# A change to a kernel

A Trainium2 kernel in raw Bass. Each change is traced through the code before it is run; then its result is given, and at the end why.

## The inputs

From the reference program:

~~~python
D_MODEL = 1024
BATCH = 1
SEQ = 1024
DEPTH = 2
GLA_HEADS = 4
GLA_DK = 64
GLA_DV = 128
GLA_GATE_RANK = 16
GLA_TAU = 16.0
GLA_CHUNK = 64
MLA_HEADS = 4
MLA_NOPE = 128
MLA_ROPE = 64
MLA_V = 128
MLA_Q_RANK = 256
MLA_KV_RANK = 128
ROPE_THETA = 10000.0
ATTN_BLOCK = 128
D_GLA = GLA_HEADS * GLA_DV
D_MLA = MLA_HEADS * MLA_V
D_MIX = D_GLA + D_MLA
D_FF = 4 * D_MODEL
N_MOD = 6
RMS_EPS = 1e-6
IN_SIZES = (GLA_HEADS * GLA_DK, GLA_HEADS * GLA_DK, D_GLA, D_GLA, GLA_GATE_RANK,
            MLA_Q_RANK, MLA_KV_RANK, MLA_ROPE)
D_IN = sum(IN_SIZES)
DEPTH_2 = 1
HEAD_DIM = 64
D_ATTN = D_MODEL // 2
N_HEADS = D_ATTN // HEAD_DIM
DILATED_GROUPS = ((128, 1), (512, 4), (2048, 16))
N_GROUPS = len(DILATED_GROUPS)
N_QKV = 3 * N_GROUPS * N_HEADS * HEAD_DIM
D_HYENA = D_MODEL // 2
HYENA_ORDER = 2
FILTER_EMB = 33
FILTER_WIDTH = 64
DECAY_TARGET = 1e-2
FAST_DECAY_PCT = 0.3
SLOW_DECAY_PCT = 1.5
N_IN = N_QKV + D_ATTN + 3 * D_HYENA + D_HYENA + 2 * D_MODEL
LN_EPS = 1e-5
def setup_inputs(seed=0):
    out = dict(first_inputs(seed))
    for name, value in second_inputs(seed + 1).items():
        if name != "x":
            out[name + "_2"] = value
    return out
def setup_inputs(seed=0):
    import zlib
    import numpy as np
    out = dict(_drawn_inputs(seed))
    spreads = {}
    factors = {'gla_out_norm': 7.305,
     'q_a_norm': 8.0,
     'kv_a_norm': 8.0,
     'q_norm_nope': 8.0,
     'k_norm_nope': 8.0,
     'q_norm_rope': 8.0,
     'k_norm_rope': 8.0,
     'b_ada_2': 54.908,
     'b_in_2': 64.0,
     'conv_b_2': 64.0,
     'filt_freq_2': 13.216,
     'filt_bias_2': 25.211,
     'w_proj_attn_2': 10.452,
     'b_out_2': 64.0,
     'ln_b_2': 5.907,
     'filt_b2_2': 2.941,
     'filt_b3_2': 4.241}
    for name, (base, spread) in spreads.items():
        noise = np.random.default_rng([zlib.crc32(name.encode()), seed]).standard_normal(out[name].shape)
        drawn = base * np.exp(spread * noise) if base else spread * noise
        out[name] = __import__('jax').numpy.asarray(drawn.astype(out[name].dtype))
    for name, factor in factors.items():
        out[name] = (out[name] * factor).astype(out[name].dtype)
    return out
~~~

## The kernel

This version passes the check below. Parts that the changes do not touch are left out, as marked.

~~~python
import math
from contextlib import ExitStack
from dataclasses import dataclass
import numpy as np
import concourse.bass as bass
from concourse import mybir
from concourse.alu_op_type import AluOpType as ALU
F = mybir.dt.float32
R = mybir.dt.float32r
I32 = mybir.dt.int32
U8 = mybir.dt.uint8
ACT = mybir.ActivationFunctionType
AX = mybir.AxisListType
P = 128
HP = 64
S = 1024
# ... lines 17 to 29 left out
HALF = (slice(0, HS), slice(HS, S))
# ... lines 31 to 34 left out
    at = 0
# ... lines 36 to 61 left out
class Signal:
    every = []
    def __init__(self, sem):
        self.sem, self.n, self.at = sem, 0, {}
        Signal.every.append(self)
    def next(self, *event, by=1):
        self.n += by
        self.at[event] = self.n
        return self.sem, by
    def __getitem__(self, event):
        event = event if isinstance(event, tuple) else (event,)
# ... lines 73 to 84 left out
def in_order(*parts):
    live = [[next(p), i, p] for i, p in enumerate(parts)]
    while live:
        first = min(live, key=lambda x: x[:2])
        first[0] = next(first[2], None)
        if first[0] is None:
            live.remove(first)
TILE = 11.3
# ... lines 93 to 100 left out
def first_tile(at, step=2.4):
    return lambda k: at + step * k
def second_tile(at, step=2.4):
# ... lines 104 to 122 left out
def mlp_at(l, q):
    return norm_at(l, 1) + FIRST + TILE * q
def mlp_end(l, q):
    return mlp_at(l, 0) + 18.4 if q == 0 else mlp_at(l, q + 1)
SECOND = mlp_at(1, 64)
# ... lines 128 to 148 left out
    return HYENA + ORDER * o + SPECTRUM * (2 * m + cs)
def inverse_at(o, par, j):
    return HYENA + ORDER * o + 8 * SPECTRUM + 0.5 + TILE / 2 * (4 * par + j)
# ... lines 152 to 163 stand in the diff
    plan = [(("dft", cs, m), filter_tick(cs, m, 0)) for cs in range(2) for m in range(4)]
    for l in range(DEPTH):
        plan += [(("win", l, m), win_at(l, i) if i != 1 else win_at(l, 0) + 18.4) for i, m in enumerate(WIN_ORDER)]
        plan += [(("wout", l, part, m), wout_at(l, part, 2 * m)) for part in range(2) for m in range(4)]
        for g in range(4):
            plan += [(("up", l, g * 8 + m), mlp_at(l, 16 * g + m) if g or m != 1 else mlp_end(l, 0)) for m in range(8)]
            plan += [(("down", l, g * 8 + m), mlp_at(l, 16 * g + 8 + m)) for m in range(8)]
    plan += [(("win2", tile), project_at(p) if p != 1 else project_end(0, 1)) for p, tile in enumerate(PROJECTED)]
    plan += [(("win2", 36 + n), rest_at(n)) for n in range(20)]
    for o in range(2):
# ... lines 174 to 180 stand in the diff
    q += [(0, j, gla_at(0, 0) + 20 + 5.4 * (j - 16)) for j in range(16, 48)]
    q += [(1, j, mlp_at(0, j) + 4) for j in range(48)]
    q += [(2, j, mlp_at(1, 2 * j) + 4) for j in range(24)]
    return q
WEIGHTS = weight_plan()
TILE_OF = {}
# ... lines 187 to 189 left out
class Memory:
    def __init__(self, nc, top):
# ... lines 192 to 194 left out
        self.X = sb(top, "X", [P, 8, S])
# ... lines 196 to 201 left out
        self.ident, self.ones, self.onesbd, self.rotm = (self.const[:, i, :] for i in range(4))
# ... lines 203 to 207 left out
        self.rstat = sb(top, "rstat", [P, 24])
# ... lines 209 to 234 left out
        with ExitStack() as mix:
# ... lines 236 to 243 left out
            with ExitStack() as c:
                hi, lo = sb(c, "hi1", [P, 8, S], R), sb(c, "lo1", [P, 8, S], R)
# ... lines 246 to 272 left out
        with ExitStack() as c:
            hi, lo = sb(c, "hi2", [P, 8, S], R), sb(c, "lo2", [P, 8, S], R)
            with ExitStack() as c2:
                zq, rs = sb(c2, "zq2", [P, 4, S]), sb(c2, "rs2", [P, S])
# ... lines 277 to 321 left out
def build(nc, D, out):
    Signal.every.clear()
    top = ExitStack()
    with top:
        m = Memory(nc, top)
        def signal(name):
            return Signal(top.enter_context(nc.semaphore(name)))
        PS, X, raw, WH, WL, QK, VT = m.PS, m.X, m.raw, m.WH, m.WL, m.QK, m.VT
        ident, ones, vecs, mod, mod1 = m.ident, m.ones, m.vecs, m.mod, m.mod1
        bank = [PS[:, b, :] for b in range(8)]
        MODS = [mod[:, 0:48], mod[:, 48:96], mod[:, 96:120]]
        t_eps, t_ln_eps = m.col[:, 0:1], m.col[:, 1:2]
        def vc(name, i=0, rows=slice(0, P)):
            c = VCOLS[name] + i
            return vecs[rows, c:c + 1]
# ... lines 337 to 344 left out
        W_HI, W_LO, W_MM = signal("weights_high"), signal("weights_low"), signal("weights_multiplied")
        ADA_IN = [signal("ada_loaded_0"), signal("ada_loaded_1")]
        ADA_DOT, ADA_OK = signal("ada_dotted"), signal("modulation_ready")
# ... lines 348 to 358 left out
        NO_PE, NO_ACT, NO_DVE = signal("norm_pe"), signal("norm_act"), signal("norm_dve")
# ... lines 360 to 362 left out
        GL_PE, GL_ACT, GL_DVE = signal("gla_pe"), signal("gla_act"), signal("gla_dve")
        GL_WG, GL_POOL = signal("gla_gate_loaded"), signal("gla_pool")
        ML_PE, ML_ACT, ML_DVE = signal("mla_pe"), signal("mla_act"), signal("mla_dve")
        ML_W, ML_WKV, ML_ROPE = signal("mla_query_loaded"), signal("mla_key_value_loaded"), signal("mla_rope_loaded")
# ... lines 367 to 373 stand in the diff
        HY_PE, HY_ACT, HY_DVE = signal("hyena_pe"), signal("hyena_act"), signal("hyena_dve")
        W_TABLE, FBIAS_IN = signal("table_low"), signal("filter_bias_loaded")
        CB_IN = [signal("spectrum_loaded_0"), signal("spectrum_loaded_1")]
        R_IN = [signal("gates_loaded_0"), signal("gates_loaded_1")]
        MG_PE, MG_ACT, MG_DVE = signal("merge_pe"), signal("merge_act"), signal("merge_dve")
        XB_IN, XB2_IN = signal("x_back"), [signal("x_back_2_0"), signal("x_back_2_1")]
        FO_ACT, FO_DVE = signal("wout2_act"), signal("wout2_dve")
        FN_ACT, FN_DVE, OUT = signal("final_act"), signal("final_dve"), signal("out_stored")
        SPARE = m.const[:, :, :].rearrange("p a b -> p (a b)")
        def spare_pe(pe, b, n, x=SPARE):
            for _ in range(n):
                pe.matmul(bank[b], x[:, 0:P], x, start=True, stop=True)
        def spare_norm_pe(pe, l, part):
# ... lines 387 to 389 left out
            elif l:
                pe.wait_ge(*UP_DVE["x", 0, 3, 6])
            else:
                pe.wait_ge(*FI_DVE["sum", (1, 3), 1])
# ... lines 394 to 449 left out
        def ada_pool(pool):
# ... lines 451 to 508 left out
        def setup_pool(pool):
            yield 0.0
            pool.memset(m.ft[:, 0, :], 1.0).then_inc(*FE_POOL.next("ones"))
# ... lines 512 to 679 left out
        def filters_pool(pool):
            for cs, nt, at in FILTER_TICKS:
                yield FILTERS + 12 + at + 3
                pool.wait_ge(*FI_ACT["high", (cs, nt, 1)])
                pool.tensor_tensor(m.hl[:, nt, 1, :], m.ft[:, (2 * nt + 1) % 4, :], m.hh[:, nt, 1, :].bitcast(F),
                                   ALU.subtract).then_inc(*FI_POOL.next("low", (cs, nt, 1)))
# ... lines 686 to 818 left out
                dve.tensor_tensor(y, y, t, ALU.mult).then_inc(*NO_DVE.next("rs", l, part, hf))
# ... lines 820 to 872 left out
        def gemm_by_halves_pe(pe, j, at, hi, lo, b, free, step=1.4):
# ... lines 874 to 885 left out
        def gemm_pe(pe, j, at, hi, lo, b, first, free, step=1.4):
# ... lines 887 to 901 left out
        def half_done(j, hf):
            return W_MM[j] if hf else W_MM[j, "first half"]
# ... lines 904 to 912 left out
            def free(hf):
                if i > 1:
                    pe.wait_ge(*WI_ACT["evac", l, WIN_ORDER[i - 1 if i > 2 else 0], hf])
                elif l:
                    pe.wait_ge(*UP_DVE["x", 0, 3, 6 + i])
                else:
                    pe.wait_ge(*FI_DVE["sum", (1, 3), 1])
# ... lines 920 to 1294 left out
                    dve.tensor_tensor(x, x, m.vf[:, hd, HALF[hf]], ALU.mult).then_inc(*GL_DVE.next("gated", l, 2 * pr + hd, hf))
# ... lines 1296 to 1794 left out
        def mlp_tiles_pe(pe, l, tiles):
            hi, lo = m.norm2[:2]
            for q in tiles:
                g, up, n, j = mlp_key(l, q)
                at = first_tile(mlp_at(l, 0)) if q == 0 else second_tile(mlp_at(l, 0)) if q == 1 else mlp_at(l, q)
                def first(k, hf):
# ... lines 1801 to 1804 left out
                def free(hf):
                    if q > 1:
                        pe.wait_ge(*mlp_left(l, q - 2, hf))
                    elif q == 0:
                        pe.wait_ge(*WO_DVE["x", l, 7])
                    elif hf:
                        pe.wait_ge(*bank_left(l, mla_units(l)[0][0][-1]))
                    else:
                        pe.wait_ge(*AT_ACT["turned", l, 3, 3])
# ... lines 1814 to 1844 left out
        def mlp_dve(dve, l):
            for q in range(64):
# ... lines 1847 to 1849 left out
                if up:
# ... lines 1851 to 1857 left out
                    for hf in range(2):
                        yield at + 0.6 + 0.3 * hf
                        dve.wait_ge(*UP_ACT["high", l, g, n, hf])
                        dve.tensor_tensor(m.al[:, n, HALF[hf]], m.rl[:, hf, :], m.ah[:, n, HALF[hf]].bitcast(F),
                                          ALU.subtract).then_inc(*UP_DVE.next("low", l, g, n, hf))
# ... lines 1863 to 1866 left out
                dve.wait_ge(*(UP_DVE["x", l, g - 1, n] if g else WO_DVE["x", l, n]))
                for hf in range(2):
                    if l and q == 63:
                        yield at + 0.2 - (0 if hf else TILE / 2)
                    dve.wait_ge(*half_done(j, hf))
# ... lines 1872 to 1875 left out
                for hf in range(2 if g == 3 and l == 0 and 0 < n < 7 else 0):
                    yield at + 0.6 + 0.3 * hf
                    acc = m.rl[:, hf, :]
                    dve.wait_ge(*UP_ACT["square", l, n, hf])
                    if n > 1:
                        dve.wait_ge(*UP_DVE["squares", l, n - 1, hf])
                    dve.tensor_tensor(acc, acc, m.sq1[:, :], ALU.add).then_inc(*UP_DVE.next("squares", l, n, hf))
# ... lines 1883 to 1894 left out
        LAYER = [Layer(SECOND, [m.Yb[:, i, :] for i in range(4)] + [m.X2[:, i, :] for i in range(4)], m.cond[:, :], halves_of_rl,
                       m.adab[:, 0, :], m.adab[:, 1, :], m.lmean[:, :], m.lrs[:, :], [m.ltmp[:, i, :] for i in range(2)], 4),
# ... lines 1897 to 1914 stand in the diff
                yield L.at + 0.1 + 2.9 * hf
                pe.wait_ge(*LS_DVE["sums", w, 7, hf])
                if hf == 0:
                    pe.wait_ge(*LS_ACT["shift", w])
                pe.matmul(bank[L.bank + hf], ones[:, :], L.sums[:, HALF[hf]], start=True, stop=True).then_inc(
# ... lines 1920 to 1941 stand in the diff
                act.activation(L.square if n else L.squares, L.d[n], ACT.Square, bias=0.0).then_inc(
# ... lines 1943 to 1964 stand in the diff
                act.activation(y, y, ACT.Exp, bias=0.0, scale=-0.5).then_inc(*ACT_OWN.next())
                act.wait_ge(*ACT_OWN.now())
                act.activation(a, y, ACT.Square, bias=0.0).then_inc(*LS_ACT.next("again", w, hf))
        def layer_dve(dve, w):
            L = LAYER[w]
# ... lines 1970 to 1999 stand in the diff
                    dve.tensor_tensor(L.squares[:, cs], L.squares[:, cs], L.square[:, cs], ALU.add).then_inc(
                        *LS_DVE.next("squares", *event))
        def layer_stats_dve(dve, w):
# ... lines 2003 to 2016 stand in the diff
                dve.wait_ge(*DVE_OWN.now())
# ... lines 2018 to 2035 stand in the diff
            for i in range(8):
                yield SECOND + 0.2 * i
                sp.wait_ge(*UP_DVE["x", 1, 3, i])
                sp.dma_start(D["sp_x"][i], X[:, i, :]).then_inc(*X_SAVED.next(2, by=16))
        def second_dve(dve):
# ... lines 2041 to 2049 stand in the diff
                dve.wait_ge(*LS_DVE["centred", 0, 0, hf])
                if hf == 0:
                    dve.wait_ge(*ADA_OK[2, 24])
                d = L.d[0][:, HALF[hf]]
                dve.scalar_tensor_tensor(out=d, in0=d, scalar=mod1[:, 0:1], in1=L.rs[:, HALF[hf]], op0=ALU.mult,
                                         op1=ALU.mult).then_inc(*NO_DVE.next("scaled", 2, 0, hf))
            for i in range(1, 9):
# ... lines 2057 to 2063 stand in the diff
                                             op1=ALU.mult).then_inc(*NO_DVE.next("scaled", 2, i))
                b = i - 1
                for hf in range(1 if b else 2):
                    yield SECOND + (7.0 if b + hf == 0 else 9.0 if b == 0 else 11 + CENTRED * (i - 1))
                    cs, event = (slice(0, S), (2, b)) if b else (HALF[hf], (2, b, hf))
                    dve.wait_ge(*NO_ACT["high", event])
                    dve.scalar_tensor_tensor(out=m.lo3[:, b, cs], in0=L.d[b][:, cs], scalar=m2[:, b:b + 1],
                                             in1=m.hi3[:, b, cs].bitcast(F), op0=ALU.add, op1=ALU.subtract).then_inc(
                        *NO_DVE.next("low", *event))
                NO_DVE.at["low", 2, b] = NO_DVE.n
        def second_act(act):
            d = LAYER[0].d
            for hf in range(2):
                yield SECOND + 6.9 + 1.5 * hf
                act.wait_ge(*NO_DVE["scaled", 2, 0, hf])
                act.activation(m.hi3[:, 0, HALF[hf]], d[0][:, HALF[hf]], ACT.Identity, bias=m2[:, 0:1]).then_inc(
                    *NO_ACT.next("high", (2, 0, hf)))
            for i in range(1, 8):
                yield SECOND + 10.7 + CENTRED * (i - 1)
                act.wait_ge(*NO_DVE["scaled", 2, i])
                act.activation(m.hi3[:, i, :], d[i], ACT.Identity, bias=m2[:, i:i + 1]).then_inc(*NO_ACT.next("high", (2, i)))
# ... lines 2085 to 2098 left out
        def project_tiles_pe(pe, tiles):
            for p in tiles:
                def first(k, hf):
                    pe.wait_ge(*(NO_DVE["low", 2, k] if k else NO_DVE["low", 2, 0, hf]))
                def free(hf):
                    if p > 1:
                        pe.wait_ge(*PJ_ACT[p - 1 if p > 2 else 0, hf])
                    else:
                        pe.wait_ge(*UP_DVE["x", 1, 3, 6 + p])
# ... lines 2108 to 2312 left out
                    dve.tensor_tensor(MB[q], MB[q], DN, ALU.subtract).then_inc(*DA_DVE.next("less", u, q))
# ... lines 2314 to 2404 left out
                def free(hf):
                    if n > 1:
                        pe.wait_ge(*(RE_ACT["padded", n - 2, hf] if 4 <= n - 2 < 16 else RE_DVE["gated", n - 2, hf]))
                    elif n:
                        pe.wait_ge(*DA_DVE["scored", BLOCKS - 2])
                    else:
                        pe.wait_ge(*PJ_ACT[51, hf])
# ... lines 2412 to 2576 left out
                        dve.tensor_tensor(m.zc[:, cs, 1, :], a, b, ALU.subtract).then_inc(*HY_DVE.next("sum", o, mt, cs))
        def product_at(o, mt):
            return spectrum_end(o, mt, 1) + (5 if mt == 3 else 2)
        def product_pool(pool):
            for o in range(2):
                for mt in range(4):
                    n = 4 * o + mt
                    yield product_at(*((o, mt - 2) if mt > 1 else (0, mt + 2))) + 10 if n > 1 else HYENA - 0.2
                    if n > 1:
                        pool.wait_ge(*HY_DVE["multiplied", (o, mt - 2) if mt > 1 else (0, mt + 2)])
                    else:
                        for i in range(2):
                            pool.wait_ge(*FS_OUT[i][1, 3])
                        pool.wait_ge(*W_MM[TILE_OF["win2", 55][0]])
                    pool.dma_start(m.cb[:, mt % 2], D["sp_c"][o, mt]).then_inc(*CB_IN[mt % 2].next(n, by=16))
# ... lines 2592 to 2629 left out
        def inverse_act(act):
            for o in range(2):
                for par in range(2):
                    for j in range(4):
                        for k8 in (j, 4 + j):
                            yield spread_inverse_at(o, par, j) + 0.7 * (k8 > 3) - 0.7
                            act.wait_ge(*HY_DVE["product", (o, j)])
                            if par:
                                act.wait_ge(*W_MM[idft_tile(o, 0, j)])
                            else:
                                act.wait_ge(*W_MM[TILE_OF["dft", 1, 3][1 + o], k8])
                            act.activation(m.zh[:, k8, :], m.Yf[:, k8, par, :], ACT.Copy).then_inc(
                                *HY_ACT.next("spread", o, par, k8))
        def spread_inverse_dve(dve):
            for o in range(2):
                for par in range(2):
                    for j in range(4):
                        for k8 in (j, 4 + j):
                            yield (inverse_at(o, 0, 0) - 7.7 if par + j == 0 else spread_inverse_at(o, par, j)) + 0.1 * (k8 > 3)
                            dve.wait_ge(*HY_ACT["spread", o, par, k8])
                            dve.tensor_tensor(m.zl[:, k8, :], m.Yf[:, k8, par, :], m.zh[:, k8, :].bitcast(F),
                                              ALU.subtract).then_inc(*HY_DVE.next("spread", o, par, k8))
        def inverse_dve(dve):
            for o in range(2):
                for par in range(2):
                    for ct in range(4):
                        yield inverse_at(o, par, 4) + 0.75 * ct
                        zp = X[:, ct, par::2]
                        gp = X[:, 4 + ct, par::2] if o == 0 else X2[:, ct, par::2]
                        if ct == 0:
                            dve.wait_ge(*W_MM[idft_tile(o, par, 3)])
                            dve.wait_ge(*RE_DVE["gate", 19, 1])
                        dve.tensor_tensor(zp, bank[inverse_bank(o, par, ct)], gp, ALU.mult).then_inc(
                            *HY_DVE.next("filtered", o, par, ct))
        def inverse_pe(pe):
            for o in range(2):
                for par in range(2):
                    for j in range(4):
                        t = idft_tile(o, par, j)
                        wh, wl = weight_tile(t, 2)
# ... lines 2670 to 2703 left out
        def merge_act(act):
# ... lines 2705 to 2721 left out
        def merged_parts(i):
            return (m.hi5, m.lo5) if i < 4 else (m.hi4, m.lo4)
        def merged_act(act):
            for i in range(8):
                yield merged_at(i)
                act.wait_ge(*MG_DVE["merged", i])
                if i < 4:
                    act.wait_ge(*HY_DVE["filtered", 1, 1, 3])
                    act.wait_ge(*W_MM[idft_tile(1, 1, 3)])
                else:
                    act.wait_ge(*W_MM[TILE_OF["proj", 7][0]])
                act.activation(merged_parts(i)[0][:, i, :], X[:, i, :], ACT.Copy).then_inc(*MG_ACT.next("high", 1, i))
        def merge_pe(pe):
            for mt in range(8):
                j = TILE_OF["proj", mt][0]
                wh, wl = weight_tile(j)
# ... lines 2738 to 2752 left out
                mm.then_inc(*W_MM.next(j))
        def merge_dve(dve):
            for i in range(8):
                yield MERGE + (-4 + 0.9 * i if i < 4 else 3.2 + 1.2 * (i - 4))
                dve.wait_ge(*MG_ACT["high", 0, i])
                dve.tensor_tensor(m.lo4[:, i, :], Yb[:, i, :] if i < 4 else X[:, i - 4, :], m.hi4[:, i, :].bitcast(F),
                                  ALU.subtract).then_inc(*MG_DVE.next("low", 0, i))
            for mt in range(8):
                yield proj_at(mt + 1) + 0.2
                b0 = 4 * ((mt + 1) % 2)
                dve.wait_ge(*W_MM[TILE_OF["proj", mt][0]])
# ... lines 2764 to 2768 left out
                dve.wait_ge(*MG_DVE["gated", mt, 1])
                dve.tensor_tensor(X[:, mt, :], R_SLOT[mt % 2][:, 0, :], R_SLOT[mt % 2][:, 1, :], ALU.add).then_inc(
                    *MG_DVE.next("merged", mt))
        def merged_dve(dve):
            for i in range(8):
                hi, lo = merged_parts(i)
                yield merged_at(i) + 1
                dve.wait_ge(*MG_ACT["high", 1, i])
                if i < 4:
                    dve.wait_ge(*MG_DVE["low", 0, 3])
                dve.tensor_tensor(lo[:, i, :], X[:, i, :], hi[:, i, :].bitcast(F), ALU.subtract).then_inc(
                    *MG_DVE.next("low", 1, i))
        def wout2_sp(sp):
            for i in range(8):
                yield merged_at(i) + 2
                if i == 0:
                    sp.wait_ge(*X_SAVED[2])
# ... lines 2786 to 2867 stand in the diff
        def sp_program(sp):
            in_order(weights_sp(sp), setup_sp(sp), filter_spectra_sp(sp), rope_sp(sp), *per_layer(win_sp, sp),
                     *per_layer(gla_sp, sp), *per_layer(mla_sp, sp), *per_layer(wout_sp, sp),
# ... lines 2871 to 2877 left out
        def pe_program(pe):
            in_order(setup_pe(pe), filters_pe(pe), filter_spectra_pe(pe), *norms(norm_pe, pe), *norms(spare_norm_pe, pe), *[win_tile_pe(pe, l, 0) for l in range(DEPTH)], *per_layer(win_pe, pe),
                     *per_layer(win_values_pe, pe), *per_layer(gla_decays_pe, pe), *per_layer(gla_levels_pe, pe),
# ... lines 2881 to 2887 stand in the diff
                     *per_layer(gla_decays_dve, dve), *per_layer(gla_levels_dve, dve), *per_layer(gla_states_dve, dve), *per_layer(gla_exponents_dve, dve),
# ... lines 2889 to 2895 stand in the diff
                     *per_layer(gla_decays_act, act), *per_layer(gla_outputs_act, act), *per_layer(gla_squares_act, act),
# ... lines 2897 to 2905 stand in the diff
            program(COUNT)
        for s in Signal.every:
# ... lines 2908 to 2916 left out
    part, power = np.frexp(table)
# ... lines 2918 to 3027 left out
    d["wout2"] = tiles(x["w_out_2"][0])
# ... lines 3029 to 3050 left out
~~~

## The check

Each version is built for the chip and then run in the instruction-level simulator with its race detector on. The run must end, and the outputs must be finite and agree with the reference within bounds. A version can fail by a data race, a semaphore race, a deadlock, NaN or inf, wrong values, a read of memory that it has not written, or a refusal by the build. The simulator fills memory that was never written with NaN and refuses most reads of bytes that still belong to an earlier tile.

## Change 1, to the kernel above

~~~diff
--- before.py
+++ after.py
@@ -152,12 +152,11 @@
 MERGE = inverse_at(1, 1, 4)
 def proj_at(m):
     return MERGE + 0.3 + TILE * m
-def wout2_at(n):
-    return proj_at(8) + 0.5 + TILE * n
-FINAL = wout2_at(8)
-def shifted_at(w, n):
-    end = wout2_at(n + 1) if w else mlp_at(1, 57 + n)
-    return end + (8 if n == 0 else 2.5)
+def wout2_at(hf, n):
+    return proj_at(8) + 0.5 + TILE / 2 * (8 * hf + n)
+FINAL = wout2_at(2, 0)
+def shifted_at(n):
+    return mlp_at(1, 57 + n) + (8 if n == 0 else 2.5)
 PROJECTED = [t for u in range(12) for t in (4 * (u % 3) + u // 3, 12 + 4 * (u % 3) + u // 3, 24 + 4 * (u % 3) + u // 3, 56 + u)]
 PROJECTED += range(68, 72)
 def weight_plan():
@@ -174,7 +173,7 @@
         plan += [(("dft", cs, m), spectrum_at(o, m, cs)) for m in range(4) for cs in range(2)]
         plan += [(("idft", 4 * par + j), inverse_at(o, par, j)) for par in range(2) for j in range(4)]
     plan += [(("proj", m), proj_at(m)) for m in range(8)]
-    plan += [(("wout2", m), wout2_at(m)) for m in range(8)]
+    plan += [(("wout2", n), wout2_at(hf, n)) for hf in range(2) for n in range(8)]
     return plan
 def ada_plan():
     q = [(0, 8 * (j % 2) + j // 2, FILTERS + (28 + 4 * j if j < 6 else 70 + 3.8 * (j - 6))) for j in range(16)]
@@ -367,7 +366,7 @@
         AT_PE, AT_ACT, AT_DVE = signal("attend_pe"), signal("attend_act"), signal("attend_dve")
         WO_ACT, WO_DVE = signal("wout_act"), signal("wout_dve")
         UP_ACT, UP_DVE = signal("mlp_act"), signal("mlp_dve")
-        LS_PE, LS_ACT, LS_DVE = signal("ln_pe"), signal("ln_act"), signal("ln_dve")
+        LS_PE, LS_ACT, LS_DVE, LS_POOL = signal("ln_pe"), signal("ln_act"), signal("ln_dve"), signal("ln_pool")
         DI_IN, PJ_ACT, GH_OUT = signal("dist_loaded"), signal("project_act"), [signal("gate_stored_0"), signal("gate_stored_1")]
         DA_PE, DA_ACT, DA_DVE = signal("dilated_pe"), signal("dilated_act"), signal("dilated_dve")
         RE_ACT, RE_DVE = signal("rest_act"), signal("rest_dve")
@@ -1897,18 +1896,16 @@
                  Layer(FINAL, [X[:, i, :] for i in range(8)], m.X2[:, 0, :], m.X2[:, 1, :], m.X2[:, 2, :], m.X2[:, 3, :],
                        m.fmean[:, :], m.frs[:, :], [m.ftmp[:, i, :] for i in range(2)], 0)]
         def layer_input(e, w, n, hf):
-            e.wait_ge(*(FO_DVE["x", n, hf] if w else UP_DVE["x", 1, 3, n, hf]))
-        def last_less(w, hf):
-            return FO_DVE["x", 7, hf] if w else LS_DVE["less", 0, 7, hf]
+            e.wait_ge(*UP_DVE["x", 1, 3, n, hf])
         def two_banks(b):
             return PS[:, b:b + 2, :]
         def layer_pe(pe, w):
             L = LAYER[w]
-            yield shifted_at(w, 0) - 5
+            yield shifted_at(0) - 5
             for hf in range(2):
                 layer_input(pe, w, 0, hf)
                 if hf == 0:
-                    pe.wait_ge(*(MG_DVE["gated", 7, 1] if w else NO_DVE["rs", 1, 1]))
+                    pe.wait_ge(*NO_DVE["rs", 1, 1])
                 mm = pe.matmul(bank[L.bank + hf], ones[:, :], X[:, 0, HALF[hf]], start=True, stop=True)
             mm.then_inc(*LS_PE.next("shift", w))
             for hf in range(2):
@@ -1920,22 +1917,19 @@
                     *LS_PE.next("sum", w, hf))
                 yield L.at + 1.1 + 2.9 * hf
                 pe.wait_ge(*LS_DVE["squares", w, 7, hf])
-                if w == 0:
-                    pe.wait_ge(*AT_ACT[("out" if hf else "exp"), 1, 3, 4])
+                pe.wait_ge(*AT_ACT[("out" if hf else "exp"), 1, 3, 4])
                 pe.matmul(bank[L.bank + 2 + hf], ones[:, :], L.squares[:, HALF[hf]], start=True, stop=True).then_inc(
                     *LS_PE.next("squares", w, hf))
-            if w == 0:
-                pe.wait_ge(*UP_DVE["x", 1, 3, 6])
-                spare_pe(pe, 0, 4)
+            pe.wait_ge(*UP_DVE["x", 1, 3, 6])
+            spare_pe(pe, 0, 4)
         def layer_act(act, w):
             L = LAYER[w]
-            yield shifted_at(w, 0) - 2
+            yield shifted_at(0) - 2
             act.wait_ge(*LS_PE["shift", w])
-            if w == 0:
-                act.wait_ge(*ADA_DOT[119])
+            act.wait_ge(*ADA_DOT[119])
             act.activation(halves(L.shift), two_banks(L.bank), ACT.Copy, scale=1.0 / P).then_inc(*LS_ACT.next("shift", w))
             for n in range(7):
-                yield shifted_at(w, n) + 1.3
+                yield shifted_at(n) + 1.3
                 act.wait_ge(*LS_DVE["less", w, n])
                 if n > 1:
                     act.wait_ge(*LS_DVE["squares", w, n - 1])
@@ -1943,22 +1937,26 @@
                     *LS_ACT.next("square", w, n))
             for hf in range(2):
                 yield L.at + (1.7 if hf else -4.0)
-                act.wait_ge(*last_less(w, hf))
+                act.wait_ge(*LS_DVE["less", w, 7, hf])
                 if hf == 0:
                     act.wait_ge(*LS_DVE["squares", w, 6])
                 act.activation(L.square[:, HALF[hf]], L.d[7][:, HALF[hf]], ACT.Square, bias=0.0).then_inc(
                     *LS_ACT.next("square", w, 7, hf))
+        def stats_at(w, hf):
+            if w == 0:
+                return SECOND
+            return FINAL + 1.6 if hf else wout2_at(1, 0) + 4
         def layer_stats_act(act, w):
             L = LAYER[w]
-            yield L.at - 2.5
+            yield stats_at(w, 0) - 2.5
             act.preload_act_table_set(EXPLN)
             for hf in range(2):
                 a, v, y = L.tmp[0][:, HALF[hf]], L.tmp[1][:, HALF[hf]], L.rs[:, HALF[hf]]
-                yield L.at + 1.0 + 2.3 * hf
+                yield stats_at(w, hf) + 1.0 + (0 if w else 2.3) * hf
                 act.wait_ge(*LS_PE["sum", w, hf])
                 act.activation(a, bank[L.bank + hf], ACT.Square, bias=0.0, scale=1.0 / S).then_inc(*LS_ACT.next("mean square", w, hf))
                 act.activation(L.mean[:, HALF[hf]], bank[L.bank + hf], ACT.Copy, scale=1.0 / S).then_inc(*LS_ACT.next("mean", w, hf))
-                yield L.at + 3.9 + 2.0 * hf
+                yield stats_at(w, hf) + 3.9 + (0 if w else 2.0) * hf
                 act.wait_ge(*LS_DVE["variance", w, hf])
                 act.activation(y, v, ACT.Ln, bias=t_ln_eps).then_inc(*ACT_OWN.next())
                 act.wait_ge(*ACT_OWN.now())
@@ -1970,30 +1968,22 @@
             for n in range(8):
                 for hf in range(1 if n < 7 else 2):
                     cs, event = (HALF[hf], (w, n, hf)) if n == 7 else (slice(0, S), (w, n))
-                    yield shifted_at(w, n) if n < 7 else L.at + (0.9 if hf else -4.8)
+                    yield shifted_at(n) if n < 7 else L.at + (0.9 if hf else -4.8)
                     for h in (range(2) if n < 7 else (hf,)):
                         layer_input(dve, w, n, h)
-                    if w and n == 7:
-                        dve.tensor_tensor(L.sums[:, cs], L.sums[:, cs], L.d[n][:, cs], ALU.add).then_inc(
-                            *LS_DVE.next("sums", *event))
-                        yield L.at + (2.3 if hf else -3.0)
-                        dve.wait_ge(*LS_ACT["square", w, 7, hf])
-                        dve.tensor_tensor(L.squares[:, cs], L.squares[:, cs], L.square[:, cs], ALU.add).then_inc(
-                            *LS_DVE.next("squares", *event))
-                        continue
                     dve.wait_ge(*LS_ACT["shift", w])
-                    if w == n == 0:
+                    if n == 0:
                         dve.wait_ge(*W_MM[mlp_key(1, 55)[3]])
                     dve.tensor_tensor(L.d[n][:, cs], X[:, n, cs], L.shift[:, cs], ALU.subtract).then_inc(
                         *LS_DVE.next("less", *event))
                     if n == 0:
                         continue
                     dve.wait_ge(*LS_DVE.now())
-                    if w == 0 and n == 1:
+                    if n == 1:
                         dve.wait_ge(*UP_DVE["low", 1, 3, 7, 1])
                     was = L.d[0] if n == 1 else L.sums
                     dve.tensor_tensor(L.sums[:, cs], was[:, cs], L.d[n][:, cs], ALU.add).then_inc(*LS_DVE.next("sums", *event))
-                    yield shifted_at(w, n) + 3 if n < 7 else L.at + (2.3 if hf else -3.0)
+                    yield shifted_at(n) + 3 if n < 7 else L.at + (2.3 if hf else -3.0)
                     dve.wait_ge(*LS_ACT[("square",) + event])
                     if n > 1:
                         dve.wait_ge(*LS_DVE["squares", w, n - 1] if n < 7 else LS_DVE["squares", w, 6])
@@ -2003,14 +1993,14 @@
             L = LAYER[w]
             for hf in range(2):
                 a, v, y = L.tmp[0][:, HALF[hf]], L.tmp[1][:, HALF[hf]], L.rs[:, HALF[hf]]
-                yield L.at + 1.5 + 2.1 * hf
+                yield stats_at(w, hf) + 1.5 + (0 if w else 2.1) * hf
                 dve.wait_ge(*LS_PE["squares", w, hf])
                 dve.wait_ge(*LS_ACT["mean square", w, hf])
                 dve.scalar_tensor_tensor(out=v, in0=bank[L.bank + 2 + hf], scalar=1.0 / S, in1=a, op0=ALU.mult,
                                          op1=ALU.subtract).then_inc(*LS_DVE.next("variance", w, hf))
             for hf in range(2):
                 a, v, y = L.tmp[0][:, HALF[hf]], L.tmp[1][:, HALF[hf]], L.rs[:, HALF[hf]]
-                yield L.at + 5.7 + 1.5 * hf
+                yield stats_at(w, hf) + 5.7 + (0 if w else 1.5) * hf
                 dve.wait_ge(*LS_ACT["again", w, hf])
                 dve.scalar_tensor_tensor(out=a, in0=v, scalar=LN_EPS, in1=a, op0=ALU.add, op1=ALU.mult).then_inc(
                     *DVE_OWN.next())
@@ -2018,18 +2008,18 @@
                 dve.tensor_scalar(a, a, -0.5, 1.5, ALU.mult, ALU.add).then_inc(*DVE_OWN.next())
                 dve.wait_ge(*DVE_OWN.now())
                 dve.tensor_tensor(y, y, a, ALU.mult).then_inc(*LS_DVE.next("rs", w, hf))
-        def centre_dve(dve, w, i, hf=None):
-            L = LAYER[w]
+        def centre_dve(dve, i, hf=None):
+            L = LAYER[0]
             cs = slice(0, S) if hf is None else HALF[hf]
             for h in range(2) if hf is None else (hf,):
-                dve.wait_ge(*LS_ACT["mean", w, h])
+                dve.wait_ge(*LS_ACT["mean", 0, h])
             if i == 7:
                 for h in range(2):
-                    dve.wait_ge(*LS_ACT["square", w, 7, h])
+                    dve.wait_ge(*LS_ACT["square", 0, 7, h])
             else:
-                dve.wait_ge(*LS_ACT["square", w, i])
+                dve.wait_ge(*LS_ACT["square", 0, i])
             dve.tensor_tensor(L.d[i][:, cs], L.d[i][:, cs], L.mean[:, cs], ALU.subtract).then_inc(
-                *LS_DVE.next("centred", w, i, *(() if hf is None else (hf,))))
+                *LS_DVE.next("centred", 0, i, *(() if hf is None else (hf,))))
         Yb, X2 = m.Yb, m.X2
         m2 = MODS[2]
         def second_sp(sp):
@@ -2041,9 +2031,9 @@
             L = LAYER[0]
             for hf in range(2):
                 yield SECOND + 3.4 + 1.2 * hf
-                centre_dve(dve, 0, 0, hf)
+                centre_dve(dve, 0, hf)
             yield SECOND + 6.8
-            centre_dve(dve, 0, 1)
+            centre_dve(dve, 1)
             for hf in range(2):
                 yield SECOND + 6.3 + 1.5 * hf
                 dve.wait_ge(*LS_DVE["rs", 0, hf])
@@ -2057,7 +2047,7 @@
                 if i < 8:
                     if i > 1:
                         yield SECOND + 8 + CENTRED * (i - 1)
-                        centre_dve(dve, 0, i)
+                        centre_dve(dve, i)
                     yield SECOND + 9.4 + CENTRED * (i - 1)
                     dve.wait_ge(*LS_DVE["centred", 0, i])
                     dve.scalar_tensor_tensor(out=L.d[i], in0=L.d[i], scalar=mod1[:, i:i + 1], in1=L.rs, op0=ALU.mult,
@@ -2786,82 +2776,153 @@
                 sp.wait_ge(*MG_DVE["low", 1, i])
                 sp.dma_start(X[:, i, :], D["sp_x"][i]).then_inc(*XB2_IN[i // 4].next(0, by=16))
         def wout2_pe(pe):
-            for n in range(8):
-                def free(hf):
-                    pe.wait_ge(*(FO_DVE["x", n - 2, hf] if n > 1 else MG_DVE["gated", 6, 1]))
-                j, b = TILE_OF["wout2", n][0], 4 + 2 * (n % 2)
+            order = [(0, 0, k) for k in range(6)] + [(0, 1, k) for k in range(6)]
+            order += [(0, n, k) for n in range(2) for k in (6, 7)]
+            order += [(hf, n, k) for hf in range(2) for n in range(8) for k in range(8) if hf or n > 1]
+            for x, (hf, n, k) in enumerate(order):
+                i, j = 8 * hf + n, TILE_OF["wout2", n][hf]
                 wh, wl = weight_tile(j)
-                order = [(k, hf) for hf in range(2) for k in range(8)] if n == 7 else \
-                        [(k, hf) for k in range(8) for hf in range(2)]
-                for x, (k, hf) in enumerate(order):
-                    hi, lo = merged_parts(k)
-                    yield wout2_at(n) + 0.7 * x
+                hi, lo = merged_parts(k)
+                b = bank[4 + i % 4]
+                yield wout2_at(0, 0) + TILE / 16 * x
+                if k == 0:
+                    pe.wait_ge(*W_LO[j])
+                    pe.wait_ge(*(FO_DVE["x", (i - 4) % 8, (i - 4) // 8] if i > 3 else MG_DVE["gated", 6, 1]))
+                if i == 0:
+                    pe.wait_ge(*MG_DVE["low", 1, k])
+                for w, r in ((wh, hi), (wh, lo), (wl, hi)):
+                    mm = pe.matmul(b, w[:, k, :], r[:, k, HALF[hf]], start=k == 0 and w is wh and r is hi,
+                                   stop=k == 7 and w is wl)
+                if k == 7:
+                    mm.then_inc(*W_MM.next(j))
+        BIAS = m.rstat[:, 0:8]
+        def last_at(hf, n):
+            return wout2_at(hf, n + 1) + (4.4 if hf == n == 0 else 0.2)
+        def last_less(n, hf):
+            return FO_DVE["x", n, hf] if n > 1 else LS_DVE["less", 1, n, hf]
+        def last_norm_pe(pe):
+            L = LAYER[1]
+            for hf in range(2):
+                yield wout2_at(hf, 2) + (2.9 if hf == 0 else -2.9)
+                pe.wait_ge(*FO_DVE["x", 0, hf])
+                pe.wait_ge(*MG_DVE["gated", 7, 1])
+                pe.matmul(bank[hf], ones[:, :], X[:, 0, HALF[hf]], start=True, stop=True).then_inc(*LS_PE.next("shift", 1, hf))
+                for x, (what, b) in enumerate((("sum", hf), ("squares", 2 + hf))):
+                    yield stats_at(1, hf) + (0.2 + 0.8 * x if hf else 0.1 + 0.1 * x)
+                    pe.wait_ge(*LS_DVE["squares" if x else "sums", 1, 7, hf])
                     if x == 0:
-                        pe.wait_ge(*W_LO[j])
-                    if n == 0:
-                        pe.wait_ge(*MG_DVE["low", 1, k])
-                    if k == 0:
-                        free(hf)
-                    for w, r in ((wh, hi), (wh, lo), (wl, hi)):
-                        mm = pe.matmul(bank[b + hf], w[:, k, :], r[:, k, HALF[hf]], start=k == 0 and w is wh and r is hi,
-                                       stop=k == 7 and w is wl)
-                    if k == 7:
-                        mm.then_inc(*W_MM.next(*((j,) if hf else (j, "first half"))))
-        BIAS = m.rstat[:, 0:8]
+                        pe.wait_ge(*LS_ACT["shift", 1, hf])
+                    pe.matmul(bank[b], ones[:, :], (L.squares if x else L.sums)[:, HALF[hf]], start=True, stop=True).then_inc(
+                        *LS_PE.next(what, 1, hf))
         def wout2_act(act):
             for n in range(8):
-                yield wout2_at(n if n else 1) + (3 if n else -1)
+                yield wout2_at(0, n) + 2
                 act.wait_ge(*XB2_IN[n // 4][0])
                 if n == 0:
                     act.wait_ge(*FO_DVE["bias"])
                 act.activation(X[:, n, :], X[:, n, :], ACT.Identity, bias=BIAS[:, n:n + 1], scale=ALPHA).then_inc(
                     *FO_ACT.next("residual", n))
+        def last_squares_act(act):
+            L = LAYER[1]
+            for hf in range(2):
+                yield wout2_at(hf, 2) + (3.9 if hf == 0 else -1.9)
+                act.wait_ge(*LS_PE["shift", 1, hf])
+                act.activation(L.shift[:, HALF[hf]], bank[hf], ACT.Copy, scale=1.0 / P).then_inc(*LS_ACT.next("shift", 1, hf))
+                for n in range(8):
+                    yield last_at(hf, max(n, 2 - hf) if n < 2 else n) + (0.9 if n > 1 else 2.0)
+                    act.wait_ge(*last_less(n, hf))
+                    if n > 1:
+                        act.wait_ge(*LS_POOL["squares", n - 1, hf])
+                    act.activation((L.square if n else L.squares)[:, HALF[hf]], X[:, n, HALF[hf]], ACT.Square, bias=0.0).then_inc(
+                        *LS_ACT.next("square", 1, n, hf))
+        def last_sums_pool(pool):
+            L = LAYER[1]
+            for hf in range(2):
+                for n in range(1, 7):
+                    yield last_at(hf, n) + 0.9
+                    if n == 1:
+                        pool.wait_ge(*last_less(0, hf))
+                    else:
+                        pool.wait_ge(*LS_POOL["sums", n - 1, hf])
+                    pool.wait_ge(*last_less(n, hf))
+                    was = X[:, 0, HALF[hf]] if n == 1 else L.sums[:, HALF[hf]]
+                    pool.tensor_tensor(L.sums[:, HALF[hf]], was, X[:, n, HALF[hf]], ALU.add).then_inc(
+                        *LS_POOL.next("sums", n, hf))
+                    yield last_at(hf, n) + 2.4
+                    pool.wait_ge(*LS_ACT["square", 1, n, hf])
+                    if n > 1:
+                        pool.wait_ge(*LS_POOL["squares", n - 1, hf])
+                    pool.tensor_tensor(L.squares[:, HALF[hf]], L.squares[:, HALF[hf]], L.square[:, HALF[hf]], ALU.add).then_inc(
+                        *LS_POOL.next("squares", n, hf))
         def wout2_dve(dve):
+            L = LAYER[1]
             yield proj_at(7)
             dve.wait_ge(*ADA_OK[2, 24])
             dve.tensor_tensor(BIAS, vecs[:, VCOLS["b_out"]:VCOLS["b_out"] + 8], m2[:, 16:24], ALU.mult).then_inc(
                 *FO_DVE.next("bias"))
-            for n in range(8):
-                if n == 7:
-                    yield wout2_at(7) + 4.8
-                    dve.wait_ge(*FO_ACT["residual", 7])
-                    dve.wait_ge(*LS_ACT["shift", 1])
-                    dve.tensor_tensor(X[:, 7, :], X[:, 7, :], LAYER[1].shift, ALU.subtract).then_inc(*FO_DVE.next("shifted"))
-                    dve.wait_ge(*FO_DVE["shifted"])
-                for hf in range(2):
-                    yield wout2_at(n + 1) + 0.2 - (TILE / 2 if n == 7 and hf == 0 else 0)
-                    dve.wait_ge(*FO_ACT["residual", n])
-                    dve.wait_ge(*half_done(TILE_OF["wout2", n][0], hf))
+            for hf in range(2):
+                for n in range(8):
                     x = X[:, n, HALF[hf]]
-                    dve.scalar_tensor_tensor(out=x, in0=bank[4 + 2 * (n % 2) + hf], scalar=m2[:, 16 + n:17 + n], in1=x,
+                    if n > 1:
+                        yield wout2_at(hf, n) + 4.0
+                        dve.wait_ge(*FO_ACT["residual", n])
+                        dve.wait_ge(*LS_ACT["shift", 1, hf])
+                        dve.tensor_tensor(x, x, L.shift[:, HALF[hf]], ALU.subtract).then_inc(*FO_DVE.next("shifted", n, hf))
+                    yield last_at(hf, n)
+                    dve.wait_ge(*(FO_DVE["shifted", n, hf] if n > 1 else FO_ACT["residual", n]))
+                    dve.wait_ge(*W_MM[TILE_OF["wout2", n][hf]])
+                    dve.scalar_tensor_tensor(out=x, in0=bank[4 + (8 * hf + n) % 4], scalar=m2[:, 16 + n:17 + n], in1=x,
                                              op0=ALU.mult, op1=ALU.add).then_inc(*FO_DVE.next("x", n, hf))
+                    if n == 1:
+                        for i in range(2):
+                            yield wout2_at(hf, 2) + (5.0 if hf == 0 else 1.0) + 0.1 * i
+                            dve.wait_ge(*LS_ACT["shift", 1, hf])
+                            dve.wait_ge(*FO_DVE["x", i, hf])
+                            y = X[:, i, HALF[hf]]
+                            dve.tensor_tensor(y, y, L.shift[:, HALF[hf]], ALU.subtract).then_inc(*LS_DVE.next("less", 1, i, hf))
+                yield last_at(hf, 7) + 0.8
+                dve.wait_ge(*LS_POOL["sums", 6, hf])
+                dve.wait_ge(*FO_DVE["x", 7, hf])
+                dve.tensor_tensor(L.sums[:, HALF[hf]], L.sums[:, HALF[hf]], X[:, 7, HALF[hf]], ALU.add).then_inc(
+                    *LS_DVE.next("sums", 1, 7, hf))
+                dve.wait_ge(*LS_POOL["squares", 6, hf])
+                dve.wait_ge(*LS_ACT["square", 1, 7, hf])
+                dve.tensor_tensor(L.squares[:, HALF[hf]], L.squares[:, HALF[hf]], L.square[:, HALF[hf]], ALU.add).then_inc(
+                    *LS_DVE.next("squares", 1, 7, hf))
+        def final_at(hf, i):
+            return FINAL + 9.0 + 1.4 * i if hf else wout2_at(1, 3) + 3.5 * i
+        def final_centre_dve(dve):
+            L = LAYER[1]
+            for hf in range(2):
+                for i in range(8):
+                    yield FINAL + (5.2 + 0.1 * i if i < 3 else 8.4 + 1.4 * (i - 3)) if hf else final_at(0, i)
+                    dve.wait_ge(*LS_ACT["mean", 1, hf])
+                    dve.wait_ge(*LS_ACT["square", 1, i, hf])
+                    x = X[:, i, HALF[hf]]
+                    dve.tensor_tensor(x, x, L.mean[:, HALF[hf]], ALU.subtract).then_inc(*LS_DVE.next("centred", 1, i, hf))
         def final_dve(dve):
-            for i in range(8):
-                yield FINAL + (4 + i if i < 3 else 5 + 2.5 * i)
-                centre_dve(dve, 1, i)
-        def final_scale_dve(dve):
             L = LAYER[1]
-            for i in range(8):
-                yield FINAL + 10 + 2.5 * i
-                for hf in range(2):
+            for hf in range(2):
+                for i in range(8):
+                    yield final_at(hf, i) + 0.7
                     dve.wait_ge(*LS_DVE["rs", 1, hf])
-                dve.wait_ge(*LS_DVE["centred", 1, i])
-                for cs in HALF if i == 7 else (slice(0, S),):
-                    dve.scalar_tensor_tensor(out=L.d[i][:, cs], in0=L.d[i][:, cs], scalar=vc("ln_g", i), in1=L.rs[:, cs],
-                                             op0=ALU.mult, op1=ALU.mult).then_inc(*FN_DVE.next(i, cs.start))
+                    dve.wait_ge(*LS_DVE["centred", 1, i, hf])
+                    x = X[:, i, HALF[hf]]
+                    dve.scalar_tensor_tensor(out=x, in0=x, scalar=vc("ln_g", i), in1=L.rs[:, HALF[hf]], op0=ALU.mult,
+                                             op1=ALU.mult).then_inc(*FN_DVE.next(i, hf))
         def final_act(act):
-            for i in range(8):
-                yield FINAL + 11.5 + 2.5 * i
-                for cs in HALF if i == 7 else (slice(0, S),):
-                    act.wait_ge(*FN_DVE[i, cs.start])
-                    act.activation(X[:, i, cs], X[:, i, cs], ACT.Identity, bias=vc("ln_b", i)).then_inc(
-                        *FN_ACT.next(i, cs.start))
+            for hf in range(2):
+                for i in range(8):
+                    yield final_at(hf, i) + 1.5
+                    act.wait_ge(*FN_DVE[i, hf])
+                    x = X[:, i, HALF[hf]]
+                    act.activation(x, x, ACT.Identity, bias=vc("ln_b", i)).then_inc(*FN_ACT.next(i, hf))
         def final_sp(sp):
-            for i in range(8):
-                yield FINAL + 13 + 2.5 * i
-                for cs in HALF if i == 7 else (slice(0, S),):
-                    sp.wait_ge(*FN_ACT[i, cs.start])
-                    sp.dma_start(out[i * P:(i + 1) * P, cs], X[:, i, cs]).then_inc(*OUT.next(0, by=16))
+            for hf in range(2):
+                for i in range(8):
+                    yield final_at(hf, i) + 2.3
+                    sp.wait_ge(*FN_ACT[i, hf])
+                    sp.dma_start(out[i * P:(i + 1) * P, HALF[hf]], X[:, i, HALF[hf]]).then_inc(*OUT.next(0, by=16))
             sp.wait_ge(*OUT[0])
         def per_layer(part, engine):
             return [part(engine, l) for l in range(DEPTH)]
@@ -2881,7 +2942,7 @@
                      *per_layer(gla_outputs_pe, pe), *lanes(mla_pe, pe),
                      *blocks(attend_pe, pe), *per_layer(wout_pe, pe), *per_layer(mlp_first_pe, pe), *per_layer(mlp_pe, pe), layer_pe(pe, 0),
                      project_first_pe(pe), project_pe(pe), dilated_values_pe(pe), dilated_pe(pe), dilated_spread_pe(pe), rest_pe(pe), turned_pe(pe), spectrum_pe(pe), inverse_pe(pe),
-                     merge_pe(pe), wout2_pe(pe), layer_pe(pe, 1))
+                     merge_pe(pe), wout2_pe(pe), last_norm_pe(pe))
         def dve_program(dve):
             in_order(weights_dve(dve), ada_dve(dve), setup_dve(dve), setup_weights_dve(dve), setup_cond_dve(dve), filters_dve(dve), filter_spectra_dve(dve),
                      first_squares_dve(dve), *norms(norm_dve, dve), *per_layer(win_dve, dve), rope_dve(dve),
@@ -2889,7 +2950,7 @@
                      *per_layer(gla_normed_dve, dve), *lanes(mla_dve, dve),
                      *blocks(attend_dve, dve), *per_layer(wout_dve, dve), *per_layer(wout_sums_dve, dve), *per_layer(mlp_dve, dve), layer_dve(dve, 0), layer_stats_dve(dve, 0),
                      second_dve(dve), dilated_dve(dve), dilated_sums_dve(dve), rest_dve(dve), turned_dve(dve), spectrum_dve(dve), product_dve(dve),
-                     spread_inverse_dve(dve), inverse_dve(dve), merge_dve(dve), merged_dve(dve), wout2_dve(dve), layer_dve(dve, 1), layer_stats_dve(dve, 1), final_dve(dve), final_scale_dve(dve))
+                     spread_inverse_dve(dve), inverse_dve(dve), merge_dve(dve), merged_dve(dve), wout2_dve(dve), layer_stats_dve(dve, 1), final_centre_dve(dve), final_dve(dve))
         def act_program(act):
             in_order(weights_act(act), setup_act(act), setup_weights_act(act), filters_act(act), filter_spectra_act(act), first_squares_act(act),
                      *norms(norm_act, act), *per_layer(win_act, act), rope_act(act), *per_layer(mixer_table, act),
@@ -2897,9 +2958,9 @@
                      *per_layer(gla_spread_act, act), *per_layer(gla_gates_act, act), *lanes(mla_act, act),
                      *blocks(attend_act, act), *per_layer(wout_act, act), *per_layer(mlp_act, act), layer_act(act, 0), layer_stats_act(act, 0),
                      second_act(act), project_act(act), dilated_values_act(act), dilated_act(act), dilated_spread_act(act), rest_act(act), turned_act(act),
-                     spectrum_act(act), inverse_act(act), merge_act(act), merged_act(act), wout2_act(act), layer_act(act, 1), layer_stats_act(act, 1), final_act(act))
+                     spectrum_act(act), inverse_act(act), merge_act(act), merged_act(act), wout2_act(act), last_squares_act(act), layer_stats_act(act, 1), final_act(act))
         def pool_program(pool):
-            in_order(ada_pool(pool), setup_pool(pool), filters_pool(pool), *per_layer(gla_pool, pool), product_pool(pool))
+            in_order(ada_pool(pool), setup_pool(pool), filters_pool(pool), *per_layer(gla_pool, pool), product_pool(pool), last_sums_pool(pool))
         programs = (sp_program, pe_program, dve_program, act_program, pool_program)
         COUNT.counting = True
         for program in programs:
~~~

### Trace

1. Hunks, in order.
- `wout2_at(hf, n)` gets a half index and a step of TILE/2 = 5.65. `FINAL = wout2_at(2, 0)`. `shifted_at` loses `w`.
- The weight plan lists each `wout2` tile twice, once per half.
- A new semaphore `LS_POOL` is added.
- `layer_pe`, `layer_act` and `layer_dve` lose their `w == 1` branches (banks, `LS_*` events).
- `stats_at(w, hf)` replaces `L.at` in `layer_stats_act` and `layer_stats_dve`.
- `centre_dve` is fixed to layer 0; `second_dve` calls follow.
- `wout2_pe` runs half by half over banks 4 to 7. New are `last_norm_pe` (banks 0 to 3), `last_squares_act`, `last_sums_pool` (Pool on SBUF `L.sums`, `L.squares`), a new `wout2_dve`, `final_centre_dve`, and per-half `final_dve`, `final_act`, `final_sp`.
- The program lists swap `layer_*(…, 1)` for these.

2. Time base. Let W = `wout2_at(0, 0)`. Then `wout2_at(0, 2)` = W+11.3, `wout2_at(1, 0)` = W+45.2, `wout2_at(1, 3)` = W+62.15, FINAL = W+90.4. `stats_at(1, 0)` = W+49.2 and `stats_at(1, 1)` = W+92.0.

3. PSUM in `wout2_pe`. Tile i uses `bank[4 + i % 4]`. i = 0..3 waits `MG_DVE["gated", 6, 1]`; `merge_dve` for mt = 6 has `b0 = 4 * (7 % 2)` = 4, so banks 4 to 7 are free then. i = 4 waits `FO_DVE["x", 0, 0]` (bank 4); i = 8 waits `["x", 4, 0]`; i = 15 waits `["x", 3, 1]`, whose i is 11, bank 7. Each matches. The interleaving of tiles 0 and 1 over k 0..5 uses banks 4 and 5, two different banks, so neither start flag touches the other's group. Banks 0 to 3 wait `MG_DVE["gated", 7, 1]`, where b0 = 0.

4. Weights. `TILE_OF["wout2", n][hf]` needs two entries per name; `TILE_OF["dft", 1, 3][1 + o]` shows such lists exist. The lines that fill it and the slot release are left out. W_MM is incremented in order, tile 0 (k 7) before tile 1.

5. Pool operands. Do they touch PSUM? `L.sums`, `L.squares`, `L.square` and X are SBUF tensors of fp32, so `pool.tensor_tensor` is legal. `L.sums` n = 1 reads X 0 and X 1 after `last_less(0)` and `last_less(1)`; `L.squares` is first written by ACT at n = 0, and Pool waits the later ACT count of square 1. `L.square` is rewritten by ACT at n > 1 only after `LS_POOL["squares", n - 1, hf]`. The halves use disjoint columns. No unordered pair is seen here.

6. PE order. The shift matmul for half 0 is issued at W+14.2 and waits x(0,0), which needs tile 0: order index 13, W+9.2. Half 0's sum matmul at W+49.3 waits DVE's sums 7, which needs tile 7, index 63, W+44.5. The half 1 shift at W+53.6 needs tile 8, index 71, W+50.1. All the matmuls needed are issued earlier, so PE does not block itself.

7. DVE order for half 0. The merge of generators is `first = min(live, key=lambda x: x[:2])` followed by `next(first[2])`: a part's next body is emitted only once its current yield is the smallest, and a part's bodies keep their own order. `wout2_dve` emits half 0's sums and squares from last_at(0, 7)+0.8 = W+46.2. `layer_stats_dve` then emits variance(0) at W+49.2+1.5 = W+50.7, whose inputs come from PE (W+49.4) and ACT's mean square (W+50.2). That wait can be met.

8. ACT for half 0. `layer_stats_act` has a single loop, so Ln, Exp and "again" of half 0 follow variance(0) at W+53.1, before half 1's mean square at W+93.0. The half 1 shift by `last_squares_act` comes at W+54.6. ACT does deliver `LS_ACT["again", 1, 0]` early.

9. Who writes `LS_DVE["rs", 1, 0]`, and when is it emitted? `layer_stats_dve` keeps two separate loops. The first yields `stats_at(w, hf) + 1.5 + ...` for both halves and writes "variance"; only the second yields `+ 5.7` and ends in `LS_DVE.next("rs", w, hf)`. After variance(0) at W+50.7 the part stands at the yield for variance(1): `stats_at(1, 1) + 1.5` = FINAL+3.1 = W+93.5. The rs body of half 0 carries the label W+54.9, but it lies behind variance(1) in the same generator. So rs(0) cannot be emitted before W+93.5.

10. Who waits for it? `final_dve`, hf = 0, i = 0: `yield final_at(hf, i) + 0.7` with `final_at(0, 0)` = `wout2_at(1, 3)`, so W+62.85. Its first statement is `dve.wait_ge(*LS_DVE["rs", 1, hf])`. At that time the smallest yields on DVE are well below W+93.5: `wout2_dve` is in half 1, `final_centre_dve` near W+62 to 66. So this wait goes into the DVE stream about 30 units before the instructions that raise the count.

11. Could another increment meet the count? `LS_DVE.next` is used only by DVE parts, and the value of `at["rs", 1, 0]` is the count after every LS_DVE increment emitted up to rs(0). Those include variance(1) and rs(0) itself, both after the wait in the same queue. The semaphore therefore stops short of it. Every engine has its own in-order instruction stream, and nothing passes a semaphore wait.

12. Does any other line save it? With w = 0 the labels are SECOND+1.5, +3.6, +5.7, +7.2, which rise, so the two-loop form was harmless there. For w = 1 the new half split leaves variance(1) at W+93.5, while the first use now comes before it, at W+62.85. variance(1) in turn needs `LS_PE["squares", 1, 1]`, which needs half 1's x values from DVE beyond the blocked wait, so the cycle is closed on real data too.

13. Remaining places, briefly. `final_centre_dve` waits `LS_ACT["mean", 1, 0]` at W+62.15, issued by ACT at W+50.2, which is met. `final_act` and `final_sp` only follow FN_DVE and would stall. The store of half 1 and the final wait on OUT never complete.

14. Weighing. The self-wait on DVE is fixed by the emission order and holds on every schedule; nothing printed produces wrong data or a race before it. The forecast is that DVE stops at the first `rs` wait of `final_dve`, then PE, ACT, Pool and SP stop behind it: a deadlock.

Verdict before the run: it deadlocks (chance of passing: 3 in 100).

### Result

The version deadlocked.

~~~text
DeadlockException: Deadlock detected!
simulate(): machine quiescent with 8 timeline(s) still parked — deadlock:
  Core 0: DVE waits for an instruction of its own.
  Core 0: DVE is stuck at I-28249 (EventSemaphore, just before kernel.py:2911): ln_dve (Sem170) is 46 and must be >= 57. DVE I-28255 (TensorTensor, kernel.py:2902) would add 1, but comes 4 instructions after this wait, on the same engine; 19 more instructions would add to it.
  Core 0: PE is stuck at I-21186 (EventSemaphore, just before kernel.py:2794): weights_low (Sem109) is 268 and must be >= 269. DVE I-28252 (TensorTensor, kernel.py:444) would add 1, but comes 2 instructions after I-28249, where DVE is stuck; 3 more instructions would add to it.
  Core 0: ACT is stuck at I-33293 (Activation, kernel.py:2919): final_dve (Sem199) is 0 and must be >= 1. DVE I-28250 (TensorScalarPtr, kernel.py:2911) would add 1, but comes 1 instruction after I-28249, where DVE is stuck; 15 more instructions would add to it.
  Core 0: SP is stuck at I-1296 (DMACopy, kernel.py:2925): final_act (Sem198) is 0 and must be >= 1. ACT I-33293 (Activation, kernel.py:2919) would add 1, but ACT is stuck at it; 15 more instructions would add to it.
  Core 0: PL is stuck at I-33718 (TensorTensor, kernel.py:2849): wout2_dve (Sem197) is 19 and must be >= 21. DVE I-28258 (TensorTensor, kernel.py:2870) would add 1, but comes 6 instructions after I-28249, where DVE is stuck; 9 more instructions would add to it.
~~~

## Trying a fix

Steps 9 to 12 found this fault. The DVE wait at kernel.py:2911, `ln_dve` 46 against 57, is `final_dve` waiting for `LS_DVE["rs", 1, 0]`; `layer_stats_dve` emits it only behind variance(1). The PE, ACT, SP and Pool lines all lead back to DVE's stop.

~~~diff
--- before.py
+++ after.py
@@ -1999,4 +1999,6 @@
                 dve.scalar_tensor_tensor(out=v, in0=bank[L.bank + 2 + hf], scalar=1.0 / S, in1=a, op0=ALU.mult,
                                          op1=ALU.subtract).then_inc(*LS_DVE.next("variance", w, hf))
+        def layer_rs_dve(dve, w):
+            L = LAYER[w]
             for hf in range(2):
                 a, v, y = L.tmp[0][:, HALF[hf]], L.tmp[1][:, HALF[hf]], L.rs[:, HALF[hf]]
@@ -2949,7 +2951,7 @@
                      *per_layer(gla_decays_dve, dve), *per_layer(gla_levels_dve, dve), *per_layer(gla_states_dve, dve), *per_layer(gla_exponents_dve, dve),
                      *per_layer(gla_normed_dve, dve), *lanes(mla_dve, dve),
-                     *blocks(attend_dve, dve), *per_layer(wout_dve, dve), *per_layer(wout_sums_dve, dve), *per_layer(mlp_dve, dve), layer_dve(dve, 0), layer_stats_dve(dve, 0),
+                     *blocks(attend_dve, dve), *per_layer(wout_dve, dve), *per_layer(wout_sums_dve, dve), *per_layer(mlp_dve, dve), layer_dve(dve, 0), layer_stats_dve(dve, 0), layer_rs_dve(dve, 0),
                      second_dve(dve), dilated_dve(dve), dilated_sums_dve(dve), rest_dve(dve), turned_dve(dve), spectrum_dve(dve), product_dve(dve),
-                     spread_inverse_dve(dve), inverse_dve(dve), merge_dve(dve), merged_dve(dve), wout2_dve(dve), layer_stats_dve(dve, 1), final_centre_dve(dve), final_dve(dve))
+                     spread_inverse_dve(dve), inverse_dve(dve), merge_dve(dve), merged_dve(dve), wout2_dve(dve), layer_stats_dve(dve, 1), layer_rs_dve(dve, 1), final_centre_dve(dve), final_dve(dve))
         def act_program(act):
             in_order(weights_act(act), setup_act(act), setup_weights_act(act), filters_act(act), filter_spectra_act(act), first_squares_act(act),
~~~

As a part of its own, rs(0) is emitted at W+54.9, after variance(0) and ACT's "again" and before the wait at W+62.85; rs(1), at FINAL+7.3, also precedes its use. Layer 0 keeps its order, because its labels rise. Event counts are computed anew from the emission. The main risk is a race the deadlock hid: statistics of half 0 now write `fmean`, `frs` and `ftmp` during half 1's matmuls, and their placement is left out. Chance of passing: 82 in 100.

The patched version passed the check.

The run confirms the cause and the cure: each half's rs body now follows its own labels, and the half split stays whole. The patched version was not run on a chip. No wait is added. The race that the forecast feared, over the left-out placement of `fmean`, `frs` and `ftmp`, did not show in the simulator. The printed code shows no other place to mend.

## Why change 1 failed

`in_order` places bodies by label but keeps each generator's own order, so a late label holds back the bodies behind it. The Trainium skill's PSUM page calls the VectorE queue strict FIFO, so a wait cannot be met from behind itself. Before the change both layers used rising labels from `L.at` (+1.5, +3.6, +5.7, +7.2), and the last layer's first use stood at FINAL+10. A chip would hang too (not run).

The trace in hindsight. The verdict was right. Steps 9 and 10 decided it, and step 11's point, that no other increment reaches the count, agrees with the message.

Step 4 rested on left-out lines that fill `TILE_OF` and release weight slots. The patched version passes with those hunks unchanged, so in the simulator that doubt and the bank, Pool and column checks of steps 3 and 5 gave no fault, though no run tested one of them alone. No second fault showed.

To carry over. When a change moves the labels of generators merged by `in_order`, check that each wait on an increment of its own engine is emitted after that increment, and that a wait on another engine's increment does not lead back to an instruction behind itself. A late label earlier in a generator holds back every later body in it, whatever that body's own label says.
